# A change to a kernel

A Trainium2 kernel in Tile for eight cores. Each change is traced through the code before it is run; then its result is given, and at the end why.

## The inputs

From the reference program:

~~~python
D_MODEL = 1024
BATCH = 1
SEQ = 1024
DEPTH = 1
CHUNK = 64
D_MIX = D_MODEL
D_POOL = D_MIX // 2
POOL_WINDOWS = (2, 4, 8, 16)
N_POOL_GROUPS = len(POOL_WINDOWS)
POOL_GROUP = D_POOL // N_POOL_GROUPS
D_SGU = D_MIX - D_POOL
SGU_HEADS = 4
SGU_HEAD_DIM = D_SGU // SGU_HEADS
SGU_BLOCK = 128
D_IN = D_POOL + 2 * D_SGU
PEER_HEADS = 8
N_KEYS = 128
N_EXPERTS = N_KEYS * N_KEYS
PEER_TOPK = 16
D_QUERY = 256
D_HALF = D_QUERY // 2
PEER_TOKEN_BLOCK = 128
EPS = 1e-6
kernel_name = "hybrid_pool_sgu_peer_block"
_drawn_inputs = setup_float32
def setup_float32(seed: int = 0) -> dict:
    key = jax.random.key(0)
    ks = jax.random.split(key, 16)
    f32 = jnp.float32
    L, D = DEPTH, D_MODEL
    x = jax.random.normal(ks[0], (BATCH, SEQ, D), f32)
    norm1_g = 1.0 + 0.02 * jax.random.normal(ks[1], (L, D), f32)
    w_in = jax.random.normal(ks[2], (L, D, D_IN), f32) * D ** -0.5
    pool_w = jax.random.normal(ks[3], (L, N_POOL_GROUPS, POOL_GROUP, POOL_GROUP), f32) * POOL_GROUP ** -0.5
    pool_scale = 1.0 + 0.02 * jax.random.normal(ks[4], (L, D_POOL), f32)
    sgu_norm_g = 1.0 + 0.02 * jax.random.normal(ks[5], (L, D_SGU), f32)
    sgu_w = jax.random.normal(ks[6], (L, SGU_HEADS, SGU_BLOCK, SGU_BLOCK), f32) * SGU_BLOCK ** -0.5
    sgu_b = 1.0 + 0.02 * jax.random.normal(ks[7], (L, SGU_HEADS, SGU_BLOCK), f32)
    w_out = jax.random.normal(ks[8], (L, D_MIX, D), f32) * D_MIX ** -0.5
    norm2_g = 1.0 + 0.02 * jax.random.normal(ks[9], (L, D), f32)
    peer_wq = jax.random.normal(ks[10], (L, D, PEER_HEADS * D_QUERY), f32) * D ** -0.5
    peer_keys = jax.random.normal(ks[11], (L, 2, PEER_HEADS, N_KEYS, D_HALF), f32) * D_HALF ** -0.5
    peer_u = jax.random.normal(ks[12], (L, N_EXPERTS, D), f32) * D ** -0.5
    peer_v = jax.random.normal(ks[13], (L, N_EXPERTS, D), f32) * PEER_HEADS ** -0.5
    final_g = 1.0 + 0.02 * jax.random.normal(ks[14], (D,), f32)
    return {"x": x, "norm1_g": norm1_g, "w_in": w_in, "pool_w": pool_w,
            "pool_scale": pool_scale, "sgu_norm_g": sgu_norm_g, "sgu_w": sgu_w,
            "sgu_b": sgu_b, "w_out": w_out, "norm2_g": norm2_g, "peer_wq": peer_wq,
            "peer_keys": peer_keys, "peer_u": peer_u, "peer_v": peer_v,
            "final_g": final_g}
def setup_float32(seed=0):
    import zlib
    import numpy as np
    out = dict(_drawn_inputs(seed))
    spreads = {}
    factors = {'pool_scale': 11.663,
     'sgu_norm_g': 17.765,
     'sgu_b': 16.108,
     'norm2_g': 9.971,
     'final_g': 8.182}
    for name, (base, spread) in spreads.items():
        noise = np.random.default_rng([zlib.crc32(name.encode()), seed]).standard_normal(out[name].shape)
        drawn = base * np.exp(spread * noise) if base else spread * noise
        out[name] = __import__('jax').numpy.asarray(drawn.astype(out[name].dtype))
    for name, factor in factors.items():
        out[name] = (out[name] * factor).astype(out[name].dtype)
    return out
def setup_inputs():
    return {k: jnp.asarray(v).astype(jnp.bfloat16) for k, v in setup_float32(0).items()}
~~~

## The kernel

This version passes the check below. Parts that the changes do not touch are left out, as marked.

~~~python
from contextlib import ExitStack
import numpy as np
import ml_dtypes
import concourse.bass as bass
import concourse.tile as tile
from concourse import mybir
P = 128
ALL = [list(range(8))]
AF = mybir.ActivationFunctionType
OP = mybir.AluOpType
AX = mybir.AxisListType
F32 = mybir.dt.float32
BF = mybir.dt.bfloat16
I32 = mybir.dt.int32
NEG = -3.0e38
WINDOWS = (2, 4, 8, 16)
def input_shard_spec():
    c = ("core_a", "core_b", "hbm")
    return {"peer_wq": (None, None, c), "peer_keys": (None, None, c, None, None)}
def _bands():
    main = np.zeros((8, P, 4, P), np.float32)
    halo = np.zeros((8, 16, 4, P), np.float32)
    for c in range(8):
        for g, w in enumerate(WINDOWS):
            for t in range(P):
                pos = c * P + t
                n = min(pos + 1, w)
                for s in range(t - n + 1, t + 1):
                    if s >= 0:
                        main[c, s, g, t] += 1.0 / n
                    else:
                        halo[c, 16 + s, g, t] += 1.0 / n
                main[c, t, g, t] -= 1.0
    b = ml_dtypes.bfloat16
    return main.reshape(8, P, 512).astype(b), halo.reshape(8, 16, 512).astype(b)
def kernel(tc: tile.TileContext, ins: dict, outs: list) -> None:
    nc = tc.nc
    out = outs[0]
    b16 = ml_dtypes.bfloat16
    x = ins["x"][0]
    w_in, w_out, wq = ins["w_in"][0], ins["w_out"][0], ins["peer_wq"][0]
    u_tab, v_tab = ins["peer_u"][0], ins["peer_v"][0]
    band_np, halo_np = _bands()
    band_d = nc.inline_tensor(band_np, name="band_c")
    bhalo_d = nc.inline_tensor(halo_np, name="bhalo_c")
    ident_d = nc.inline_tensor(np.eye(P, dtype=np.float32).astype(b16), name="ident_c")
    iota_i_d = nc.inline_tensor(np.tile(np.arange(P, dtype=np.int32), (P, 1)), name="iotai_c")
    TB, GT = 16, 32
    NS = 32
    ND = P - NS
    iota_e_d = nc.inline_tensor(
        np.tile(np.repeat(np.arange(P, dtype=np.float32), TB), (P, 1)).astype(b16), name="iotae_c")
    sel_np = np.zeros((P, 8, P), np.float32)
    for s in range(8):
        for r in range(8):
            for a in range(16):
                sel_np[r * 16 + a, s, s * 16 + a] = 1.0
    sel_d = nc.inline_tensor(sel_np.reshape(P, 8 * P).astype(b16), name="sel_c")
    pid = nc.sync.partition_id()
    with (
        tc.sbuf_pool(name="mem", bufs=1) as mem,
        tc.psum_pool(name="ps", bufs=2) as pp,
    ):
        sizes = {F32: 4, I32: 4, BF: 2}
        cursor = {"E1": 152 * 1024, "L1": 168 * 1024, "G": 190 * 1024}
        limit = {"E1": 190 * 1024, "L1": 184 * 1024, "G": 212832}
        def at(off, shape, dt, name):
            return mem.tile(shape, dt, name=name, offset=off)
        def in_(region, shape, dt, name):
            n = int(np.prod(shape[1:])) * sizes[dt]
            off = cursor[region]
            cursor[region] = off + (n + 31) // 32 * 32
            assert cursor[region] <= limit[region], (region, name)
            return mem.tile(shape, dt, name=name, offset=off)
        x_own = in_("E1", [P, 1024], BF, "x_own")
        x_halo = in_("E1", [16, 1024], BF, "x_halo")
        ident = in_("G", [P, P], BF, "ident")
        nc.sync.dma_start(out=ident[:], in_=ident_d[:, :])
        nc.sync.dma_start(out=x_own[:], in_=x[bass.ds(pid * P, P), :])
        nc.sync.dma_start(out=x_halo[:], in_=x[bass.ds((pid * P + 1008) % 1024, 16), :])
        vecs = in_("G", [24, P], BF, "vecs")
        nc.scalar.dma_start(out=vecs[0:8, :], in_=ins["norm1_g"][0].rearrange("(a b) -> a b", b=P))
        nc.scalar.dma_start(out=vecs[8:16, :], in_=ins["norm2_g"][0].rearrange("(a b) -> a b", b=P))
        nc.scalar.dma_start(out=vecs[16:20, :], in_=ins["pool_scale"][0].rearrange("(a b) -> a b", b=P))
        nc.scalar.dma_start(out=vecs[20:24, :], in_=ins["sgu_norm_g"][0].rearrange("(a b) -> a b", b=P))
        w_in_s = at(114688, [P, 8, 1536], BF, "w_in_s")
        for k in range(8):
            nc.sync.dma_start(out=w_in_s[:, k, :], in_=w_in[k * P:(k + 1) * P, :])
        band = in_("E1", [P, 512], BF, "band")
        bhalo = in_("E1", [P, 512], BF, "bhalo")
        nc.gpsimd.memset(bhalo[:], 0.0)
        nc.sync.dma_start(out=band[:], in_=band_d[bass.ds(pid, 1), :, :].rearrange("a p f -> (a p) f"))
        nc.sync.dma_start(out=bhalo[0:16, :], in_=bhalo_d[bass.ds(pid, 1), :, :].rearrange("a p f -> (a p) f"))
        pool_w = in_("E1", [P, 4, P], BF, "pool_w")
        nc.sync.dma_start(out=pool_w[:], in_=ins["pool_w"][0].rearrange("g c d -> c g d"))
        sgu_w = in_("E1", [P, 4, P], BF, "sgu_w")
        nc.sync.dma_start(out=sgu_w[:], in_=ins["sgu_w"][0].rearrange("h i j -> i h j"))
        sgu_b = in_("E1", [P, 512], BF, "sgu_b")
        nc.sync.dma_start(
            out=sgu_b[:], in_=ins["sgu_b"][0].rearrange("h i -> (h i)").unsqueeze(0).to_broadcast([P, 512]))
        w_out_s = at(139264, [P, 8, 1024], BF, "w_out_s")
        w_out_v = w_out.rearrange("(k p) n -> p k n", p=P)
        for k in range(0, 8, 2):
            nc.sync.dma_start(out=w_out_s[:, k:k + 2, :], in_=w_out_v[:, k:k + 2, :])
        xs = in_("E1", [P, 1024], BF, "xs")
        nc.sync.dma_start(out=xs[ND:P, :], in_=ins["norm2_g"][0].unsqueeze(0).to_broadcast([NS, 1024]))
        keys = at(106 * 1024, [P, 2, P], BF, "keys")
        nc.sync.dma_start(out=keys[:], in_=ins["peer_keys"][0, :, 0].rearrange("p k d -> k p d"))
        u_v = u_tab.rearrange("(c i p) d -> c p i d", c=8, p=P)[bass.ds(pid, 1)].rearrange("c p i d -> (c p) i d")
        u_h = [at(16384 * n, [P, 8, 1024], BF, f"u_s{n}") for n in range(2)]
        for i in range(0, 8, 2):
            nc.sync.dma_start(out=u_h[0][:, i:i + 2, :], in_=u_v[:, i:i + 2, :])
        iota_i = in_("G", [P, P], I32, "iota_i")
        mhalf = in_("G", [P, 1], F32, "mhalf")
        nc.gpsimd.memset(mhalf[:], -0.5)
        def rstd_of(ss, n, rows, nm, lo=0):
            ms = in_("G", [P, 1], F32, nm + "_ms")
            nc.vector.tensor_scalar(ms[lo:lo + rows, :], ss, 1.0 / n, 1e-6, OP.mult, OP.add)
            r = in_("G", [P, 1], F32, nm + "_r")
            nc.gpsimd.tensor_tensor(r[lo:lo + rows, :], ms[lo:lo + rows, :], mhalf[lo:lo + rows, :], OP.pow)
            return r[lo:lo + rows, :]
        def keep_warm(n):
            for _ in range(n):
                pw = pp.tile([P, 512], F32, name="pw", tag="g")
                nc.tensor.matmul(pw[:], warm[:, 0:P], warm[:], start=True, stop=True)
        warm = in_("E1", [P, 512], BF, "warm")
        nc.vector.memset(warm[:], 0.0)
        wg = in_("E1", [P, 1], F32, "wg")
        nc.scalar.activation(wg[:], warm[:, 0:1], AF.Gelu_apprx_tanh)
        keep_warm(11)
        pt = pp.tile([P, 1024], BF, name="pt", tag="tr")
        nc.tensor.transpose(pt[:, 0:24], vecs[:], ident[0:24, 0:24])
        vcol = in_("G", [P, 24], F32, "vcol")
        nc.vector.tensor_copy(vcol[:], pt[:, 0:24])
        g1, g2, psc, gsg = vcol[:, 0:8], vcol[:, 8:16], vcol[:, 16:20], vcol[:, 20:24]
        junk = in_("E1", [P, 1024], BF, "junk")
        ss1 = in_("E1", [P, 2], F32, "ss1")
        nc.scalar.activation(junk[:], x_own[:], AF.Square, accum_out=ss1[:, 0:1])
        nc.scalar.activation(junk[0:16, :], x_halo[:], AF.Square, accum_out=ss1[0:16, 1:2])
        r1 = rstd_of(ss1[:, 0:1], 1024.0, P, "n1")
        r1h = in_("E1", [P, 1], F32, "r1h")
        nc.vector.memset(r1h[:], 0.0)
        nc.gpsimd.tensor_copy(r1h[0:16, :], rstd_of(ss1[0:16, 1:2], 1024.0, 16, "n1h"))
        xgT = in_("E1", [P, 8, 144], BF, "xgT")
        pt = pp.tile([P, 1024], BF, name="pt", tag="tr")
        for k in range(8):
            nc.tensor.transpose(pt[:, k * P:(k + 1) * P], x_own[:, k * P:(k + 1) * P], ident[:])
        for k in (0, 4):
            nc.vector.tensor_tensor(
                xgT[:, k:k + 4, 16:144], pt[:, k * P:(k + 4) * P].rearrange("p (k t) -> p k t", t=P),
                g1[:, k:k + 4].unsqueeze(2).to_broadcast([P, 4, P]), OP.mult)
        pt = pp.tile([P, 1024], BF, name="pt", tag="tr")
        for k in range(8):
            nc.tensor.transpose(pt[:, k * 16:(k + 1) * 16], x_halo[:, k * P:(k + 1) * P], ident[0:16, 0:16])
        nc.vector.tensor_tensor(
            xgT[:, :, 0:16], pt[:, 0:128].rearrange("p (k t) -> p k t", t=16),
            g1.unsqueeze(2).to_broadcast([P, 8, 16]), OP.mult)
        keep_warm(4)
        pa = pp.tile([P, 512], F32, name="pa", tag="a")
        pv = pp.tile([P, 512], F32, name="pv", tag="b")
        pu = pp.tile([P, 512], F32, name="pu", tag="a")
        ph = pp.tile([P, 512], F32, name="ph", tag="b")
        for k in range(8):
            st, sto = k == 0, k == 7
            nc.tensor.matmul(pv[:], xgT[:, k, 16:144], w_in_s[:, k, 1024:1536], start=st, stop=sto)
            nc.tensor.matmul(pa[:], xgT[:, k, 16:144], w_in_s[:, k, 0:512], start=st, stop=sto)
            nc.tensor.matmul(pu[:], xgT[:, k, 16:144], w_in_s[:, k, 512:1024], start=st, stop=sto)
            nc.tensor.matmul(ph[:], xgT[:, k, 0:P], w_in_s[:, k, 0:512], start=st, stop=sto)
        wq_s = at(96 * 1024, [P, 8, 256], BF, "wq_s")
        nc.sync.dma_start(out=wq_s[:], in_=wq.rearrange("(k p) n -> p k n", p=P))
        wsT = in_("E1", [P, 4, P], BF, "wsT")
        pt = pp.tile([P, 1024], BF, name="pt", tag="tr")
        for h in range(4):
            nc.tensor.transpose(pt[:, h * P:(h + 1) * P], sgu_w[:, h, :], ident[:])
        nc.vector.tensor_copy(wsT[:].rearrange("p h i -> p (h i)"), pt[:, 0:512])
        nc.vector.memset(wsT[64:128, :, 0:64], 0.0)
        vg = in_("E1", [P, 512], F32, "vg")
        nc.scalar.activation(vg[:], pv[:], AF.Gelu_apprx_tanh, scale=r1)
        st6 = in_("E1", [P, 6], F32, "st6")
        mv = in_("E1", [P, 2], F32, "mv")
        nc.vector.bn_stats(st6[:], vg[:])
        nc.vector.bn_aggr(mv[:], st6[:])
        rv = rstd_of(mv[:, 1:2], 1.0, P, "nv")
        a_s = in_("E1", [P, 512], BF, "a_s")
        ah_s = in_("E1", [P, 512], BF, "ah_s")
        nc.scalar.activation(a_s[:], pa[:], AF.Copy, scale=r1)
        nc.vector.tensor_scalar(ah_s[:], ph[:], r1h[:], None, OP.mult)
        ug = in_("E1", [P, 512], BF, "ug")
        nc.scalar.activation(ug[:], pu[:], AF.Gelu_apprx_tanh, scale=r1)
        abT = in_("E1", [P, 8, P], BF, "abT")
        pd = pp.tile([P, 512], F32, name="pd", tag="a")
        for g in range(4):
            sl = slice(g * P, (g + 1) * P)
            nc.tensor.matmul(pd[:, sl], a_s[:, sl], band[:, sl], start=True, stop=False)
            nc.tensor.matmul(pd[:, sl], ah_s[:, sl], bhalo[:, sl], start=False, stop=True)
        keep_warm(3)
        dT = in_("E1", [P, 512], BF, "dT")
        nc.scalar.copy(dT[:], pd[:])
        py = pp.tile([P, 512], F32, name="py", tag="b")
        for g in range(4):
            sl = slice(g * P, (g + 1) * P)
            nc.tensor.matmul(py[:, sl], pool_w[:, g, :], dT[:, sl], start=True, stop=True)
        keep_warm(4)
        nc.vector.tensor_tensor(
            abT[:, 0:4, :], py[:].rearrange("p (g t) -> p g t", t=P),
            psc.unsqueeze(2).to_broadcast([P, 4, P]), OP.mult)
        vn = in_("E1", [P, 512], BF, "vn")
        nc.vector.tensor_scalar(vn[:], vg[:], mv[:, 0:1], rv, OP.subtract, OP.mult)
        uT = pp.tile([P, 1024], BF, name="pt", tag="tr")
        for h in range(4):
            nc.tensor.transpose(uT[:, h * P:(h + 1) * P], ug[:, h * P:(h + 1) * P], ident[:])
        pg = pp.tile([P, 512], F32, name="pg", tag="a")
        for h in range(4):
            sl = slice(h * P, (h + 1) * P)
            nc.tensor.matmul(pg[:, sl], vn[:, sl], wsT[:, h, :], start=True, stop=True)
        gt = in_("E1", [P, 512], F32, "gt")
        for h in range(4):
            sl = slice(h * P, (h + 1) * P)
            nc.vector.scalar_tensor_tensor(gt[:, sl], pg[:, sl], gsg[:, h:h + 1], sgu_b[:, sl], OP.mult, OP.add)
        nc.vector.tensor_tensor(abT[:, 4:8, :].rearrange("p h t -> p (h t)"), gt[:], uT[:, 0:512], OP.mult)
        h_s = in_("G", [P, 1024], F32, "h_s")
        ss2 = in_("E1", [P, 2], F32, "ss2")
        ph0 = pp.tile([P, 512], F32, name="ph0", tag="a")
        ph1 = pp.tile([P, 512], F32, name="ph1", tag="b")
        for phn, n in ((ph0, 0), (ph1, 1)):
            for k in range(4):
                nc.tensor.matmul(phn[:], abT[:, k, :], w_out_s[:, k, n * 512:(n + 1) * 512], start=k == 0, stop=False)
        for phn, n in ((ph0, 0), (ph1, 1)):
            for k in range(4, 8):
                nc.tensor.matmul(phn[:], abT[:, k, :], w_out_s[:, k, n * 512:(n + 1) * 512], start=False, stop=k == 7)
        for n, phn in enumerate((ph0, ph1)):
            sl = slice(n * 512, (n + 1) * 512)
            nc.vector.tensor_tensor(h_s[:, sl], phn[:], x_own[:, sl], OP.add)
            nc.scalar.activation(junk[:, sl], h_s[:, sl], AF.Square, accum_out=ss2[:, n:n + 1])
        ss2t = in_("E1", [P, 1], F32, "ss2t")
        nc.vector.tensor_tensor(ss2t[:], ss2[:, 0:1], ss2[:, 1:2], OP.add)
        r2 = rstd_of(ss2t[:], 1024.0, P, "n2")
        xb = in_("E1", [P, 1024], BF, "xb")
        xbT = at(104 * 1024, [P, 8, P], BF, "xbT")
        pts = [pp.tile([P, 1024], BF, name="pt", tag="tr") for _ in range(2)]
        nc.vector.tensor_scalar(xb[:, 0:512], h_s[:, 0:512], r2, None, OP.mult)
        nc.scalar.activation(xb[:, 512:1024], h_s[:, 512:1024], AF.Copy, scale=r2)
        for k in range(8):
            nc.tensor.transpose(pts[k // 4][:, k % 4 * P:(k % 4 + 1) * P], xb[:, k * P:(k + 1) * P], ident[:])
        nc.vector.tensor_tensor(
            xbT[:, 0:4, :], pts[0][:, 0:512].rearrange("p (k t) -> p k t", t=P),
            g2[:, 0:4].unsqueeze(2).to_broadcast([P, 4, P]), OP.mult)
        nc.vector.tensor_tensor(xbT[:, 4, :], pts[1][:, 0:P], g2[:, 4:5].to_broadcast([P, P]), OP.mult)
        for k in range(1, 4):
            nc.scalar.activation(xbT[:, 4 + k, :], pts[1][:, k * P:(k + 1) * P], AF.Copy, scale=g2[:, 4 + k:5 + k])
        xs_d = tc.dram_tile([NS, 1024], BF, name="xs_d")
        nc.vector.tensor_tensor(xs[ND:P, :], xb[ND:P, :], xs[ND:P, :], OP.mult)
        xall = at(65536, [P, 8, 8, P], BF, "xall")
        Gsb = [at((96 + 8 * c) * 1024, [P, 8, 16, GT], BF, f"Gs{c}") for c in range(2)]
        Gr = [at((80 + 8 * c) * 1024, [P, 8, 16, GT], BF, f"Gr{c}") for c in range(2)]
# ... lines 256 to 259 left out
        v_s = at(112 * 1024, [P, 16, 1024], BF, "v_s")
        v_v = v_tab.rearrange("(c i p) d -> c p i d", c=8, p=P)[bass.ds(pid, 1)].rearrange("c p i d -> (c p) i d")
        iota_e = in_("L1", [P, P, TB], BF, "iota_e")
        keysT = in_("G", [P, 2, P], BF, "keysT")
        pt = pp.tile([P, 1024], BF, name="pt", tag="tr")
# ... lines 265 to 268 left out
        for p in range(2):
            pt = pp.tile([P, 1024], BF, name="pt", tag="tr")
# ... lines 271 to 275 left out
        for k2 in range(4):
            pk = pp.tile([P, 2, 256], F32, name="pk", tag="a" if k2 % 2 else "b")
            for k in range(2):
                for p in range(2):
                    nc.tensor.matmul(pk[:, k, p * P:(p + 1) * P], wqT[:, p, k2 * 2 + k, :], keysT[:, p, :],
                                     start=True, stop=True)
            eng = nc.scalar.copy if k2 % 2 else nc.vector.tensor_copy
            eng(wk[:, k2 * 2:k2 * 2 + 2, :], pk[:])
        uT_s = at(32 * 1024, [P, 8, 2048], BF, "uT_s")
        def u_transpose(i):
            pt = pp.tile([P, 1024], BF, name="pt", tag="tr")
            for k in range(8):
                nc.tensor.transpose(pt[:, k * P:(k + 1) * P], u_h[i // 8][:, i % 8, k * P:(k + 1) * P], ident[:])
            eng = nc.scalar.copy if i % 3 else nc.vector.tensor_copy
            eng(uT_s[:, :, i * P:(i + 1) * P], pt[:].rearrange("p (k e) -> p k e", e=P))
        for i in range(8):
            u_transpose(i)
        with tc.collective(replica_groups=ALL, shared_outs=[xall[:], lT[:], Gr[0][:], Gr[1][:]], sems=4) as cc:
            sems = list(cc.sems)
            inc = cc.remote_dma_broadcast_einops(
                xall[:].rearrange("p r k t -> p r (k t)"), xbT[:].rearrange("p k t -> p (k t)"),
                remote_sem=sems[0], repeat="R p f -> S p R f")
            cc.wait_inc(sems[0], inc, acquire=[xall[:]])
            def after_exchange(dst):
                nc.gpsimd.tensor_copy(dst, xall[0:1, 0:dst.shape[1], 0, 0:2])
            after_exchange(iota_i[0:1, 0:4].rearrange("p (a b) -> p a b", b=2).bitcast(BF)[:, :, 0:2])
            after_exchange(u_h[1][0:1, 0:8:2, 0:2])
            after_exchange(iota_e[0:1, 0:1, 0:2])
            after_exchange(v_s[0:1, 0:16:4, 0:2])
            after_exchange(sel[0:1, 0:1, 0:2])
            after_exchange(fg[0:1, 0:2].unsqueeze(1))
            nc.sync.dma_start(out=xs_d[:, :], in_=xs[ND:P, :])
            nc.sync.dma_start(out=iota_i[:], in_=iota_i_d[:, :])
            for i in range(0, 8, 2):
                nc.sync.dma_start(out=u_h[1][:, i:i + 2, :], in_=u_v[:, 8 + i:10 + i, :])
            nc.sync.dma_start(out=iota_e[:].rearrange("p a b -> p (a b)"), in_=iota_e_d[:, :])
            for i in range(0, 16, 4):
                nc.sync.dma_start(out=v_s[:, i:i + 4, :], in_=v_v[:, i:i + 4, :])
            nc.sync.dma_start(out=sel[:].rearrange("p a b -> p (a b)"), in_=sel_d[:, :])
            nc.sync.dma_start(out=fg[:], in_=ins["final_g"][:].unsqueeze(0).to_broadcast([P, 1024]))
            sc = at(156 * 1024, [P, 16, P], F32, "sc")
            s2b = [in_("L1", [P, P], F32, f"s2_{n}") for n in range(2)]
            t16 = in_("L1", [P, 8, 2, 16], F32, "t16")
            for q4 in range(4):
                pq = pp.tile([P, 512], F32, name="pq", tag="a" if q4 % 2 else "b")
# ... lines 321 to 324 left out
                nc.vector.scalar_tensor_tensor(
                    sc[:, q4 * 4:(q4 + 1) * 4, :].bitcast(I32), pq[:].bitcast(I32).rearrange("p (a b) -> p a b", b=P),
                    -128, iota_i[:].unsqueeze(1).to_broadcast([P, 4, P]), OP.bitwise_and, OP.bitwise_or)
                for j in range(4):
                    hp = q4 * 4 + j
                    h, p = hp // 2, hp % 2
                    s2 = s2b[j % 2]
                    nc.vector.max(t16[:, h, p, 0:8], sc[:, hp, :])
                    nc.vector.match_replace(s2[:], t16[:, h, p, 0:8], sc[:, hp, :], NEG)
                    nc.vector.max(t16[:, h, p, 8:16], s2[:])
            for i in range(8, 16):
                u_transpose(i)
            k2b = [in_("L1", [P, 54], F32, f"k2_{n}") for n in range(2)]
            ii = in_("L1", [P, 8, 2, 16], I32, "ii")
            nc.vector.tensor_scalar(ii[:, :, 0, :], t16[:, :, 0, :].bitcast(I32), 127, 7,
                                    OP.bitwise_and, OP.logical_shift_left)
            nc.vector.tensor_scalar(ii[:, :, 1, :], t16[:, :, 1, :].bitcast(I32), 127, None, OP.bitwise_and)
            mx = in_("L1", [P, 8], F32, "mx")
            nc.vector.scalar_tensor_tensor(mx[:], t16[:, :, 0, 0], 1.0, t16[:, :, 1, 0], OP.add, OP.add)
            t1m = in_("L1", [P, 8, 16], F32, "t1m")
            nc.vector.tensor_tensor(t1m[:], t16[:, :, 0, :], mx[:].unsqueeze(2).to_broadcast([P, 8, 16]), OP.subtract)
            cv = at(164 * 1024, [P, 8, 54], F32, "cv")
            ci = at(164 * 1024 + 1792, [P, 8, 54], I32, "ci")
# ... lines 348 to 379 left out
            pt = pp.tile([P, 1024], BF, name="pt", tag="tr")
# ... lines 381 to 389 left out
            def u_block(b):
                i, hf = b // 2, b % 2
                pz = pp.tile([P, 512], F32, name="pz", tag="a" if hf else "b")
                for k in range(8):
                    nc.tensor.matmul(pz[:, 0:4 * ND], uT_s[:, k, i * P:(i + 1) * P],
                                     xall[:, hf * 4:hf * 4 + 4, k, 0:ND], start=k == 0, stop=k == 7)
                nc.scalar.activation(act_h[i // 8][:, i % 8, hf * 4:hf * 4 + 4, :],
                                     pz[:, 0:4 * ND].rearrange("p (r t) -> p r t", t=ND), AF.Gelu_apprx_tanh)
# ... lines 398 to 402 left out
            def gate_hots(g, parts=(0, 1, 2)):
# ... lines 404 to 406 left out
                A, B = AB[g]
                def bc(j):
                    return lT[:, j, g * TB:(g + 1) * TB].unsqueeze(1).to_broadcast([P, P, TB])
                if 0 in parts:
# ... lines 411 to 415 left out
            def gate_sums(g, half):
                A, B = AB[g]
                c, o = g // 2, g % 2 * TB
                if o == 0 and half == 0:
                    Gs[c] = Gsb[c] if c < 2 else at(96 * 1024, [P, 8, 16, GT], BF, "Gs2")
                for t4 in range(half * TB // 2, (half + 1) * TB // 2, 4):
                    pgm = pp.tile([P, 4, P], F32, name="pgm", tag="g")
                    for t in range(4):
                        nc.tensor.matmul(pgm[:, t, :], B[:, :, t4 + t], A[:, :, t4 + t], start=True, stop=True)
                    nc.scalar.copy(
                        Gs[c][:].rearrange("p s i t -> p (s i) t")[:, :, o + t4:o + t4 + 4],
                        pgm[:].rearrange("p t f -> p f t"))
            def send_gates(cc, sem, c):
                inc = cc.remote_dma_broadcast_einops(
                    Gr[c][:].rearrange("p r i t -> p r (i t)"), Gs[c][:].rearrange("p s i t -> p s (i t)"),
                    remote_sem=sem, rearrange="R p S f -> S p R f")
                cc.wait_inc(sem, inc, acquire=[Gr[c][:]])
# ... lines 433 to 436 left out
            ysp = pp.tile([P, 8, 64], F32, name="ysp", tag="tr")
# ... lines 438 to 443 left out
            UG, VR = {}, {}
            gone = set()
            def row(kind, t, held):
                off = free[kind].pop(0)
                held[t] = (at(off * 1024, [P, 1024], BF, f"{kind}r{t}"), off)
                return held[t][0]
            def release(kind, held, t):
                freed.append((kind, held[t][1]))
            def fetch_x(t):
                if t < NS:
                    nc.sync.dma_start(out=xq[t % 4][:].rearrange("(q r) d -> q r d", r=32)[:, 0, :],
                                      in_=xs_d[t:t + 1, :].to_broadcast([4, 1024]))
            freed = []
            def fetch(upto):
                while True:
                    if len(VR) <= min(upto, NS - 1) and free["v"]:
# ... lines 460 to 471 left out
                freed.clear()
            def tick(t):
                if 0 <= t - 2 < NS:
                    e = slice(t - 2, t - 1)
# ... lines 476 to 502 left out
            W = {}
            def weigh(s, n):
                if n == 0:
                    W[s] = at((144 + 4 * (s % 2)) * 1024, [P, 16, 8, 16], BF, f"W{s}")
                c, o = s * 16 // GT, s * 16 % GT
                isl = slice(n * 8, (n + 1) * 8)
                nc.vector.tensor_tensor(
                    W[s][:, isl], act_h[n][:, :, :, s * 16:(s + 1) * 16],
                    Gr[c][:, :, isl, o:o + 16].rearrange("p r i t -> p i r t"), OP.mult)
# ... lines 512 to 537 left out
        with tc.collective(
# ... lines 539 to 541 left out
            def finish_quarter(q):
                lo = q * 32
                rows = slice(lo, lo + 32)
                if q == 3:
# ... lines 546 to 549 left out
                    f0 = pp.tile([P, 1024], BF, name="pt", tag="tr")
# ... lines 551 to 553 left out
                else:
                    f0 = pp.tile([P, 512], F32, name="f0", tag="g")
                    f1 = pp.tile([P, 512], F32, name="f1", tag="g")
                for e in range(2 if q < 3 else 0):
                    for n, fn in enumerate((f0, f1)):
                        if (q, e) != (2, 1):
                            nc.tensor.matmul(fn[:], sel[:, 2 * q + e, :], Yr[2 * q + e][:, n * 512:(n + 1) * 512],
                                             start=e == 0, stop=e == 1)
                if q != 2:
                    yield
                fs = in_("G", [P, 2], F32, f"fs{q}")
                fj = at(184 * 1024, [P, 1024], BF, f"fj{q}")
                for n, fn in enumerate((f0, f1)):
                    sl = slice(n * 512, (n + 1) * 512)
                    if q == 2:
                        nc.tensor.matmul(fn[:], sel[:, 5, :], Yr5[n][:], start=False, stop=True)
                    nc.vector.tensor_tensor(h_s[rows, sl], fn[rows, :], h_s[rows, sl], OP.add)
                    nc.scalar.activation(fj[rows, sl], h_s[rows, sl], AF.Square, accum_out=fs[rows, n:n + 1])
                yield
                ft = in_("G", [P, 1], F32, f"ft{q}")
                nc.vector.tensor_tensor(ft[rows, :], fs[rows, 0:1], fs[rows, 1:2], OP.add)
                r3 = rstd_of(ft[rows, :], 1024.0, 32, f"nf{q}", lo=lo)
                yield
                nc.vector.scalar_tensor_tensor(fin[rows, :], h_s[rows, :], r3, fg[rows, :], OP.mult, OP.mult)
                inc = cc.remote_dma_broadcast_einops(
                    fall[rows, :, :], fin[rows, :], remote_sem=sems[7 + q], repeat="R p f -> S p R f")
                cc.wait_inc(sems[7 + q], inc, acquire=[fall[rows, :, :]])
                yield
                nc.sync.dma_start(
                    out=out[0].rearrange("(r p) d -> p r d", r=8)[rows, :, :], in_=fall[rows, :, :])
            YS = {}
            def send_partial(s):
                inc = cc.remote_dma_broadcast_einops(
                    Yr[s][:], YS[s][:], remote_sem=sems[1 + s], rearrange="R (S a) d -> S (R a) d")
                cc.wait_inc(sems[1 + s], inc, acquire=[Yr[s][:]])
            fin_at = {11: 0, 19: 1, 20: 3}
            running = []
            Y = {}
            for vb in range(24):
# ... lines 593 to 618 left out
                if qd == 0:
                    Y[s] = (pp.tile([P, 512], F32, name="y0", tag="a"), pp.tile([P, 512], F32, name="y1", tag="b"))
# ... lines 621 to 652 left out
~~~

## The check

Each version is built for the chip and then run in the instruction-level simulator with its race detector on. The run must end, and the outputs must be finite and agree with the reference within bounds. A version can fail by a data race, a semaphore race, a deadlock, NaN or inf, wrong values, a read of memory that it has not written, or a refusal by the build. The simulator fills memory that was never written with NaN and refuses most reads of bytes that still belong to an earlier tile. Tile gives a tile its slot at its first write; tiles of one tag take their slots in the order in which the code first writes them, while other ready work may be reordered; a deadlock over slots is found when the kernel is built. The race detector takes semaphore waits and drains, with what follows from them, as order. Queue order serves between TensorE's matmuls and transposes, except in the row-tile case below; on another engine it does not order a compute instruction's write after an earlier compute instruction's read, whatever the distance. It also counts as data races, when nothing orders them, two engines on one PSUM bank and 32-partition quadrant, reads included; two matmuls from different row tiles of one tiling mode into one bank and quadrant; and two Pool instructions in which different Q7 cores both read or both write the same 16 partitions, the cores being counted from each operand's start partition. A wait on an engine's compute instruction covers its earlier compute instructions. Most reads of SBUF or PSUM bytes last written under another tensor's name are refused, padding included.

## Change 1, to the kernel above

~~~diff
--- before.py
+++ after.py
@@ -19,7 +19,7 @@
     return {"peer_wq": (None, None, c), "peer_keys": (None, None, c, None, None)}
 def _bands():
     main = np.zeros((8, P, 4, P), np.float32)
-    halo = np.zeros((8, 16, 4, P), np.float32)
+    halo = np.zeros((8, 16, 4, 16), np.float32)
     for c in range(8):
         for g, w in enumerate(WINDOWS):
             for t in range(P):
@@ -32,7 +32,7 @@
                         halo[c, 16 + s, g, t] += 1.0 / n
                 main[c, t, g, t] -= 1.0
     b = ml_dtypes.bfloat16
-    return main.reshape(8, P, 512).astype(b), halo.reshape(8, 16, 512).astype(b)
+    return main.reshape(8, P, 512).astype(b), halo.reshape(8, 16, 64).astype(b)
 def kernel(tc: tile.TileContext, ins: dict, outs: list) -> None:
     nc = tc.nc
     out = outs[0]
@@ -56,7 +56,6 @@
             for a in range(16):
                 sel_np[r * 16 + a, s, s * 16 + a] = 1.0
     sel_d = nc.inline_tensor(sel_np.reshape(P, 8 * P).astype(b16), name="sel_c")
-    pid = nc.sync.partition_id()
     with (
         tc.sbuf_pool(name="mem", bufs=1) as mem,
         tc.psum_pool(name="ps", bufs=2) as pp,
@@ -75,49 +74,59 @@
         x_own = in_("E1", [P, 1024], BF, "x_own")
         x_halo = in_("E1", [16, 1024], BF, "x_halo")
         ident = in_("G", [P, P], BF, "ident")
-        nc.sync.dma_start(out=ident[:], in_=ident_d[:, :])
-        nc.sync.dma_start(out=x_own[:], in_=x[bass.ds(pid * P, P), :])
-        nc.sync.dma_start(out=x_halo[:], in_=x[bass.ds((pid * P + 1008) % 1024, 16), :])
+        w_in_s = at(114688, [P, 3, 8, 512], BF, "w_in_s")
+        w_in_v = w_in.rearrange("(k p) (c n) -> p c k n", p=P, n=512)
+        def load_w_in(c, k, n):
+            nc.sync.dma_start(out=w_in_s[:, c, k:k + n, :], in_=w_in_v[:, c, k:k + n, :])
         vecs = in_("G", [24, P], BF, "vecs")
+        load_w_in(2, 0, 2)
+        nc.scalar.dma_start(out=ident[:], in_=ident_d[:, :])
         nc.scalar.dma_start(out=vecs[0:8, :], in_=ins["norm1_g"][0].rearrange("(a b) -> a b", b=P))
         nc.scalar.dma_start(out=vecs[8:16, :], in_=ins["norm2_g"][0].rearrange("(a b) -> a b", b=P))
         nc.scalar.dma_start(out=vecs[16:20, :], in_=ins["pool_scale"][0].rearrange("(a b) -> a b", b=P))
         nc.scalar.dma_start(out=vecs[20:24, :], in_=ins["sgu_norm_g"][0].rearrange("(a b) -> a b", b=P))
-        w_in_s = at(114688, [P, 8, 1536], BF, "w_in_s")
-        for k in range(8):
-            nc.sync.dma_start(out=w_in_s[:, k, :], in_=w_in[k * P:(k + 1) * P, :])
+        pid = nc.sync.partition_id()
+        nc.sync.dma_start(out=x_own[:], in_=x[bass.ds(pid * P, P), :])
+        nc.sync.dma_start(out=x_halo[:], in_=x[bass.ds((pid * P + 1008) % 1024, 16), :])
+        for k in range(2, 8, 2):
+            load_w_in(2, k, 2)
+        sgu_w = in_("E1", [P, 4, P], BF, "sgu_w")
+        nc.sync.dma_start(out=sgu_w[:], in_=ins["sgu_w"][0].rearrange("h (a r) j -> (h a) r j", r=4))
+        for k in range(0, 8, 2):
+            load_w_in(0, k, 2)
         band = in_("E1", [P, 512], BF, "band")
-        bhalo = in_("E1", [P, 512], BF, "bhalo")
+        bhalo = in_("E1", [P, 64], BF, "bhalo")
         nc.gpsimd.memset(bhalo[:], 0.0)
         nc.sync.dma_start(out=band[:], in_=band_d[bass.ds(pid, 1), :, :].rearrange("a p f -> (a p) f"))
         nc.sync.dma_start(out=bhalo[0:16, :], in_=bhalo_d[bass.ds(pid, 1), :, :].rearrange("a p f -> (a p) f"))
         pool_w = in_("E1", [P, 4, P], BF, "pool_w")
         nc.sync.dma_start(out=pool_w[:], in_=ins["pool_w"][0].rearrange("g c d -> c g d"))
-        sgu_w = in_("E1", [P, 4, P], BF, "sgu_w")
-        nc.sync.dma_start(out=sgu_w[:], in_=ins["sgu_w"][0].rearrange("h i j -> i h j"))
+        for k in range(0, 8, 2):
+            load_w_in(1, k, 2)
         sgu_b = in_("E1", [P, 512], BF, "sgu_b")
         nc.sync.dma_start(
             out=sgu_b[:], in_=ins["sgu_b"][0].rearrange("h i -> (h i)").unsqueeze(0).to_broadcast([P, 512]))
         w_out_s = at(139264, [P, 8, 1024], BF, "w_out_s")
         w_out_v = w_out.rearrange("(k p) n -> p k n", p=P)
-        for k in range(0, 8, 2):
-            nc.sync.dma_start(out=w_out_s[:, k:k + 2, :], in_=w_out_v[:, k:k + 2, :])
-        xs = in_("E1", [P, 1024], BF, "xs")
-        nc.sync.dma_start(out=xs[ND:P, :], in_=ins["norm2_g"][0].unsqueeze(0).to_broadcast([NS, 1024]))
+        for n in range(2):
+            for k in range(0, 8, 4):
+                nc.sync.dma_start(out=w_out_s[:, k:k + 4, n * 512:(n + 1) * 512],
+                                  in_=w_out_v[:, k:k + 4, n * 512:(n + 1) * 512])
         keys = at(106 * 1024, [P, 2, P], BF, "keys")
         nc.sync.dma_start(out=keys[:], in_=ins["peer_keys"][0, :, 0].rearrange("p k d -> k p d"))
+        wq_s = at(96 * 1024, [P, 8, 256], BF, "wq_s")
+        nc.sync.dma_start(out=wq_s[:], in_=wq.rearrange("(k p) n -> p k n", p=P))
+        xs = in_("E1", [P, 1024], BF, "xs")
         u_v = u_tab.rearrange("(c i p) d -> c p i d", c=8, p=P)[bass.ds(pid, 1)].rearrange("c p i d -> (c p) i d")
         u_h = [at(16384 * n, [P, 8, 1024], BF, f"u_s{n}") for n in range(2)]
-        for i in range(0, 8, 2):
+        EARLY = 6
+        for i in range(0, EARLY, 2):
             nc.sync.dma_start(out=u_h[0][:, i:i + 2, :], in_=u_v[:, i:i + 2, :])
+        nc.sync.dma_start(out=xs[ND:P, :], in_=ins["norm2_g"][0].unsqueeze(0).to_broadcast([NS, 1024]))
         iota_i = in_("G", [P, P], I32, "iota_i")
-        mhalf = in_("G", [P, 1], F32, "mhalf")
-        nc.gpsimd.memset(mhalf[:], -0.5)
-        def rstd_of(ss, n, rows, nm, lo=0):
-            ms = in_("G", [P, 1], F32, nm + "_ms")
-            nc.vector.tensor_scalar(ms[lo:lo + rows, :], ss, 1.0 / n, 1e-6, OP.mult, OP.add)
+        def rstd_of(ms, rows, nm, lo=0, eps=1e-6):
             r = in_("G", [P, 1], F32, nm + "_r")
-            nc.gpsimd.tensor_tensor(r[lo:lo + rows, :], ms[lo:lo + rows, :], mhalf[lo:lo + rows, :], OP.pow)
+            nc.gpsimd.tensor_scalar(r[lo:lo + rows, :], ms, eps, -0.5, OP.add, OP.pow)
             return r[lo:lo + rows, :]
         def keep_warm(n):
             for _ in range(n):
@@ -135,12 +144,12 @@
         g1, g2, psc, gsg = vcol[:, 0:8], vcol[:, 8:16], vcol[:, 16:20], vcol[:, 20:24]
         junk = in_("E1", [P, 1024], BF, "junk")
         ss1 = in_("E1", [P, 2], F32, "ss1")
-        nc.scalar.activation(junk[:], x_own[:], AF.Square, accum_out=ss1[:, 0:1])
-        nc.scalar.activation(junk[0:16, :], x_halo[:], AF.Square, accum_out=ss1[0:16, 1:2])
-        r1 = rstd_of(ss1[:, 0:1], 1024.0, P, "n1")
+        nc.scalar.activation(junk[:], x_own[:], AF.Square, scale=1.0 / 32, accum_out=ss1[:, 0:1])
+        nc.scalar.activation(junk[0:16, :], x_halo[:], AF.Square, scale=1.0 / 32, accum_out=ss1[0:16, 1:2])
+        r1 = rstd_of(ss1[:, 0:1], P, "n1")
         r1h = in_("E1", [P, 1], F32, "r1h")
         nc.vector.memset(r1h[:], 0.0)
-        nc.gpsimd.tensor_copy(r1h[0:16, :], rstd_of(ss1[0:16, 1:2], 1024.0, 16, "n1h"))
+        nc.gpsimd.tensor_copy(r1h[0:16, :], rstd_of(ss1[0:16, 1:2], 16, "n1h"))
         xgT = in_("E1", [P, 8, 144], BF, "xgT")
         pt = pp.tile([P, 1024], BF, name="pt", tag="tr")
         for k in range(8):
@@ -158,21 +167,19 @@
         keep_warm(4)
         pa = pp.tile([P, 512], F32, name="pa", tag="a")
         pv = pp.tile([P, 512], F32, name="pv", tag="b")
+        ph = pp.tile([P, 512], F32, name="ph", tag="b")
         pu = pp.tile([P, 512], F32, name="pu", tag="a")
-        ph = pp.tile([P, 512], F32, name="ph", tag="b")
-        for k in range(8):
-            st, sto = k == 0, k == 7
-            nc.tensor.matmul(pv[:], xgT[:, k, 16:144], w_in_s[:, k, 1024:1536], start=st, stop=sto)
-            nc.tensor.matmul(pa[:], xgT[:, k, 16:144], w_in_s[:, k, 0:512], start=st, stop=sto)
-            nc.tensor.matmul(pu[:], xgT[:, k, 16:144], w_in_s[:, k, 512:1024], start=st, stop=sto)
-            nc.tensor.matmul(ph[:], xgT[:, k, 0:P], w_in_s[:, k, 0:512], start=st, stop=sto)
-        wq_s = at(96 * 1024, [P, 8, 256], BF, "wq_s")
-        nc.sync.dma_start(out=wq_s[:], in_=wq.rearrange("(k p) n -> p k n", p=P))
+        for c, pzs in ((2, (pv,)), (0, (pa, ph)), (1, (pu,))):
+            for k in range(8):
+                for pz in pzs:
+                    lhs = xgT[:, k, 0:P] if pz is ph else xgT[:, k, 16:144]
+                    nc.tensor.matmul(pz[:], lhs, w_in_s[:, c, k, :], start=k == 0, stop=k == 7)
         wsT = in_("E1", [P, 4, P], BF, "wsT")
         pt = pp.tile([P, 1024], BF, name="pt", tag="tr")
-        for h in range(4):
-            nc.tensor.transpose(pt[:, h * P:(h + 1) * P], sgu_w[:, h, :], ident[:])
-        nc.vector.tensor_copy(wsT[:].rearrange("p h i -> p (h i)"), pt[:, 0:512])
+        for r in range(4):
+            nc.tensor.transpose(pt[:, r * P:(r + 1) * P], sgu_w[:, r, :], ident[:])
+        nc.vector.tensor_copy(wsT[:].rearrange("p h (a r) -> p r h a", r=4),
+                              pt[:, 0:512].rearrange("p (r h a) -> p r h a", r=4, h=4))
         nc.vector.memset(wsT[64:128, :, 0:64], 0.0)
         vg = in_("E1", [P, 512], F32, "vg")
         nc.scalar.activation(vg[:], pv[:], AF.Gelu_apprx_tanh, scale=r1)
@@ -180,7 +187,7 @@
         mv = in_("E1", [P, 2], F32, "mv")
         nc.vector.bn_stats(st6[:], vg[:])
         nc.vector.bn_aggr(mv[:], st6[:])
-        rv = rstd_of(mv[:, 1:2], 1.0, P, "nv")
+        rv = rstd_of(mv[:, 1:2], P, "nv")
         a_s = in_("E1", [P, 512], BF, "a_s")
         ah_s = in_("E1", [P, 512], BF, "ah_s")
         nc.scalar.activation(a_s[:], pa[:], AF.Copy, scale=r1)
@@ -191,8 +198,10 @@
         pd = pp.tile([P, 512], F32, name="pd", tag="a")
         for g in range(4):
             sl = slice(g * P, (g + 1) * P)
-            nc.tensor.matmul(pd[:, sl], a_s[:, sl], band[:, sl], start=True, stop=False)
-            nc.tensor.matmul(pd[:, sl], ah_s[:, sl], bhalo[:, sl], start=False, stop=True)
+            nc.tensor.matmul(pd[:, sl], a_s[:, sl], band[:, sl], start=g == 0, stop=False)
+        for g in range(4):
+            nc.tensor.matmul(pd[:, g * P:g * P + 16], ah_s[:, g * P:(g + 1) * P], bhalo[:, g * 16:(g + 1) * 16],
+                             start=False, stop=g == 3)
         keep_warm(3)
         dT = in_("E1", [P, 512], BF, "dT")
         nc.scalar.copy(dT[:], pd[:])
@@ -222,24 +231,22 @@
         ss2 = in_("E1", [P, 2], F32, "ss2")
         ph0 = pp.tile([P, 512], F32, name="ph0", tag="a")
         ph1 = pp.tile([P, 512], F32, name="ph1", tag="b")
-        for phn, n in ((ph0, 0), (ph1, 1)):
-            for k in range(4):
-                nc.tensor.matmul(phn[:], abT[:, k, :], w_out_s[:, k, n * 512:(n + 1) * 512], start=k == 0, stop=False)
-        for phn, n in ((ph0, 0), (ph1, 1)):
-            for k in range(4, 8):
-                nc.tensor.matmul(phn[:], abT[:, k, :], w_out_s[:, k, n * 512:(n + 1) * 512], start=False, stop=k == 7)
         for n, phn in enumerate((ph0, ph1)):
             sl = slice(n * 512, (n + 1) * 512)
-            nc.vector.tensor_tensor(h_s[:, sl], phn[:], x_own[:, sl], OP.add)
-            nc.scalar.activation(junk[:, sl], h_s[:, sl], AF.Square, accum_out=ss2[:, n:n + 1])
-        ss2t = in_("E1", [P, 1], F32, "ss2t")
-        nc.vector.tensor_tensor(ss2t[:], ss2[:, 0:1], ss2[:, 1:2], OP.add)
-        r2 = rstd_of(ss2t[:], 1024.0, P, "n2")
+            nc.tensor.matmul(phn[:], ident[:], x_own[:, sl], start=True, stop=False)
+            for k in range(8):
+                nc.tensor.matmul(phn[:], abT[:, k, :], w_out_s[:, k, sl], start=False, stop=k == 7)
+            nc.scalar.activation(junk[:, sl], phn[:], AF.Square, scale=1.0 / 32, accum_out=ss2[:, n:n + 1])
+            nc.vector.tensor_copy(h_s[:, sl], phn[:])
+            if n == 0:
+                ms2 = in_("E1", [P, 1], F32, "ms2")
+                nc.vector.tensor_scalar(ms2[:], ss2[:, 0:1], 1e-6, None, OP.add)
+        r2 = rstd_of(ss2[:, 1:2], P, "n2", eps=ms2[:])
         xb = in_("E1", [P, 1024], BF, "xb")
         xbT = at(104 * 1024, [P, 8, P], BF, "xbT")
         pts = [pp.tile([P, 1024], BF, name="pt", tag="tr") for _ in range(2)]
         nc.vector.tensor_scalar(xb[:, 0:512], h_s[:, 0:512], r2, None, OP.mult)
-        nc.scalar.activation(xb[:, 512:1024], h_s[:, 512:1024], AF.Copy, scale=r2)
+        nc.scalar.activation(xb[:, 512:1024], ph1[:], AF.Copy, scale=r2)
         for k in range(8):
             nc.tensor.transpose(pts[k // 4][:, k % 4 * P:(k % 4 + 1) * P], xb[:, k * P:(k + 1) * P], ident[:])
         nc.vector.tensor_tensor(
@@ -249,7 +256,6 @@
         for k in range(1, 4):
             nc.scalar.activation(xbT[:, 4 + k, :], pts[1][:, k * P:(k + 1) * P], AF.Copy, scale=g2[:, 4 + k:5 + k])
         xs_d = tc.dram_tile([NS, 1024], BF, name="xs_d")
-        nc.vector.tensor_tensor(xs[ND:P, :], xb[ND:P, :], xs[ND:P, :], OP.mult)
         xall = at(65536, [P, 8, 8, P], BF, "xall")
         Gsb = [at((96 + 8 * c) * 1024, [P, 8, 16, GT], BF, f"Gs{c}") for c in range(2)]
         Gr = [at((80 + 8 * c) * 1024, [P, 8, 16, GT], BF, f"Gr{c}") for c in range(2)]
@@ -288,7 +294,7 @@
                 nc.tensor.transpose(pt[:, k * P:(k + 1) * P], u_h[i // 8][:, i % 8, k * P:(k + 1) * P], ident[:])
             eng = nc.scalar.copy if i % 3 else nc.vector.tensor_copy
             eng(uT_s[:, :, i * P:(i + 1) * P], pt[:].rearrange("p (k e) -> p k e", e=P))
-        for i in range(8):
+        for i in range(EARLY):
             u_transpose(i)
         with tc.collective(replica_groups=ALL, shared_outs=[xall[:], lT[:], Gr[0][:], Gr[1][:]], sems=4) as cc:
             sems = list(cc.sems)
@@ -296,9 +302,11 @@
                 xall[:].rearrange("p r k t -> p r (k t)"), xbT[:].rearrange("p k t -> p (k t)"),
                 remote_sem=sems[0], repeat="R p f -> S p R f")
             cc.wait_inc(sems[0], inc, acquire=[xall[:]])
+            nc.gpsimd.tensor_tensor(xs[ND:P, :], xb[ND:P, :], xs[ND:P, :], OP.mult)
             def after_exchange(dst):
                 nc.gpsimd.tensor_copy(dst, xall[0:1, 0:dst.shape[1], 0, 0:2])
             after_exchange(iota_i[0:1, 0:4].rearrange("p (a b) -> p a b", b=2).bitcast(BF)[:, :, 0:2])
+            after_exchange(u_h[0][0:1, EARLY:8:2, 0:2])
             after_exchange(u_h[1][0:1, 0:8:2, 0:2])
             after_exchange(iota_e[0:1, 0:1, 0:2])
             after_exchange(v_s[0:1, 0:16:4, 0:2])
@@ -306,8 +314,8 @@
             after_exchange(fg[0:1, 0:2].unsqueeze(1))
             nc.sync.dma_start(out=xs_d[:, :], in_=xs[ND:P, :])
             nc.sync.dma_start(out=iota_i[:], in_=iota_i_d[:, :])
-            for i in range(0, 8, 2):
-                nc.sync.dma_start(out=u_h[1][:, i:i + 2, :], in_=u_v[:, 8 + i:10 + i, :])
+            for i in range(EARLY, 16, 2):
+                nc.sync.dma_start(out=u_h[i // 8][:, i % 8:i % 8 + 2, :], in_=u_v[:, i:i + 2, :])
             nc.sync.dma_start(out=iota_e[:].rearrange("p a b -> p (a b)"), in_=iota_e_d[:, :])
             for i in range(0, 16, 4):
                 nc.sync.dma_start(out=v_s[:, i:i + 4, :], in_=v_v[:, i:i + 4, :])
@@ -332,7 +340,7 @@
                     nc.vector.max(t16[:, h, p, 0:8], sc[:, hp, :])
                     nc.vector.match_replace(s2[:], t16[:, h, p, 0:8], sc[:, hp, :], NEG)
                     nc.vector.max(t16[:, h, p, 8:16], s2[:])
-            for i in range(8, 16):
+            for i in range(EARLY, 16):
                 u_transpose(i)
             k2b = [in_("L1", [P, 54], F32, f"k2_{n}") for n in range(2)]
             ii = in_("L1", [P, 8, 2, 16], I32, "ii")
@@ -562,17 +570,19 @@
                 if q != 2:
                     yield
                 fs = in_("G", [P, 2], F32, f"fs{q}")
+                ft = in_("G", [P, 1], F32, f"ft{q}")
                 fj = at(184 * 1024, [P, 1024], BF, f"fj{q}")
                 for n, fn in enumerate((f0, f1)):
                     sl = slice(n * 512, (n + 1) * 512)
                     if q == 2:
                         nc.tensor.matmul(fn[:], sel[:, 5, :], Yr5[n][:], start=False, stop=True)
                     nc.vector.tensor_tensor(h_s[rows, sl], fn[rows, :], h_s[rows, sl], OP.add)
-                    nc.scalar.activation(fj[rows, sl], h_s[rows, sl], AF.Square, accum_out=fs[rows, n:n + 1])
+                    nc.scalar.activation(fj[rows, sl], h_s[rows, sl], AF.Square, scale=1.0 / 32,
+                                         accum_out=fs[rows, n:n + 1])
+                    if n == 0:
+                        nc.vector.tensor_scalar(ft[rows, :], fs[rows, 0:1], 1e-6, None, OP.add)
                 yield
-                ft = in_("G", [P, 1], F32, f"ft{q}")
-                nc.vector.tensor_tensor(ft[rows, :], fs[rows, 0:1], fs[rows, 1:2], OP.add)
-                r3 = rstd_of(ft[rows, :], 1024.0, 32, f"nf{q}", lo=lo)
+                r3 = rstd_of(fs[rows, 1:2], 32, f"nf{q}", lo=lo, eps=ft[rows, :])
                 yield
                 nc.vector.scalar_tensor_tensor(fin[rows, :], h_s[rows, :], r3, fg[rows, :], OP.mult, OP.mult)
                 inc = cc.remote_dma_broadcast_einops(
~~~

### Trace

**1. Diff in order.**
- `_bands`: halo width 128 becomes 16, so `bhalo_c` is [8,16,64].
- `pid` is taken later; `ident` moves to the scalar queue; `w_in_s` becomes [P,3,8,512], loaded by column block.
- `sgu_w` is loaded as "(h a) r j" and earlier; `bhalo` is [P,64]; `w_out_s` loads split by column half; `wq_s` loads earlier; `xs` is allocated and loaded later; only chunks 0–5 of `u_h[0]` load early.
- `rstd_of`: one Pool `tensor_scalar` (add, pow); `mhalf` and the `_ms` tiles go; Square takes scale 1/32.
- Projection loop: tags a (`pa`, `pu`) and b (`pv`, `ph`), block by block.
- `wsT`: permuted evacuation. `pd`: one start per bank, halo on 16 columns.
- `ph0`/`ph1`: residual added by an identity matmul; `ms2`; half of `xb` from `ph1`.
- The `xs` product moves to Pool inside the collective; one more `after_exchange`; later u loads and transposes.
- `finish_quarter`: `ft` is formed after n = 0, `eps=ft`.

**2. Halo band.** The branch `halo[c, 16 + s, g, t]` needs s < 0, hence t < n-1 ≤ 15. The largest t is 14 (w = 16), inside width 16. Reshape gives 4·16 = 64, and `bhalo[:, g*16:(g+1)*16]` selects group g. Rows 16–127 come from `nc.gpsimd.memset(bhalo[:], 0.0)`; rows 0–15 are then overwritten by the DMA, an overlap of one tile that Tile orders. No column is lost.

**3. w_in.** The tile holds 3·8·512·2 = 24576 bytes: 114688 to 139264, where `w_out_s` starts. Block 2 loads k = 0–1 before `pid`, then 2, 4, 6; blocks 0 and 1 load 0, 2, 4, 6. All 24 pieces are written. Block 2 is columns 1024–1535 for `pv`, block 0 is 0–511 for `pa`/`ph`, block 1 is 512–1023 for `pu`, the old pairing. `pid` is first used by the `x_own` load, after its new line.

**4. PSUM slots in the projections.** First writes come as `pv`(b), `pa`(a), `ph`(b), `pu`(a); two slots per tag hold all four. Then `pd` takes `pa`'s slot after `a_s`, `py` takes `pv`'s after `vg`, `pg` takes `pu`'s after `ug`, `ph0` takes `pd`'s after `dT`, and `ph1` takes `ph`'s after `ah_s`. Each release precedes the need and depends on nothing later. No slot cycle.

**5. sgu_w.** Partition is h·32+a, row i = 4a+r. In DRAM the h stride is 16384 = 32·512, so (h a) is one stride. Transpose r puts column r·128+h·32+a into `pt`. The copy reads "p (r h a)" and writes `wsT` at h, 4a+r. Sample: h = 1, i = 6 gives a = 1, r = 2, column 256+32+1 = 289, which is sgu_w[1,6,:]. Correct. The operand has three free dims; the `wsT[64:128, :, 0:64]` memset still follows.

**6. Does one start for `pd` lose partial sums?** Band g=0 has start and clears the bits of the whole 2 KiB bank on all four quadrants. Bands 1–3 find clear bits on their disjoint columns and overwrite. Halo g then adds on columns g·128 to +15, whose bits are set. The Trainium skill's PSUM page gives this idiom, first flag only on the first matmul in the bank, with disjoint columns. It fails if g=0 runs after g=1; but all four bands become ready together from one `a_s` and one `band`, are issued in code order, and TensorE matmuls complete in program order. The only reader, `nc.scalar.copy(dT[:], pd[:])`, covers all writes. Sums stand.

**7. rstd.** Square with scale 1/32 sums h²/1024, the mean square. Pool computes (ms + 1e-6)^-0.5. Input, output and pointer scalar are F32 SBUF with equal start partitions, so no PSUM reaches Pool. For n2: `ms2` = first half + 1e-6, then `ss2[:,1:2]` + `ms2`. For "nv" the variance enters directly, formerly multiplied by 1.0. Pool neighbours: r1 on 128 partitions and n1h on 0–15 both give partitions 0–15 to core 0, as does the copy to `r1h`.

**8. Residual and `ph1`.** `ident.T @ x_own` has start=True, then k = 0–7 accumulate with stop at 7. `w_out_s` halves: k 0–3 and 4–7 for each n, all loaded. Readers of one bank are ACT Square, DVE copy and, for `ph1`, ACT Copy into `xb`. Could ACT and DVE collide? Tile serialises a same-bank pair of two engines within a tensor, reads included. `ph1` stays live until `xb`; the later b tiles `pk` at k2 = 0 and 2 take `py`'s slot and then `ph1`'s, and `xb` needs neither.

**9. E1 offsets, since `xb` and `xs` live longer.** In bytes: `x_own` 155648, `x_halo` 157696, `sgu_w` 159744, `band` 160768, `bhalo` 161792, `pool_w` 161920, `sgu_b` 162944, `xs` 163968–166016. Continuing through `warm`, `wg`, `junk`, `ss1`, `r1h`, `xgT`, `wsT`, `vg`, `st6`, `mv`, `a_s`, `ah_s`, `ug`, `abT`, `dT`, `vn`, `gt`, `ss2`, `ms2`, `xb` is 183904–185952. The limit is 194560.

`iota_e` is 172032–176128 if first in L1; neither `xs` nor `xb` meets it. `sc` is 159744–167936 and covers `xs`, but its first write comes after `xs_d` has read `xs` in the code, so the slot waits for that DMA. The printed L1 tiles, counted from 168K, reach about 180192, below `xb`. The homes of `wqT`, `wk`, `sel`, `lT`, `fg` are left out, so an overlap with `xb` there is neither shown nor excluded.

**10. Pool product on `xs`.** `xs[ND:P, :]` is first written by the `norm2_g` DMA, then multiplied in place by `xb[ND:P, :]`: SBUF bf16, partitions 96–127 for all operands. Counted from start partition 96, cores 0 and 1 do the work, while the earlier r2 instruction used cores 6 and 7 on 96–127. Is it ordered? `xb` waits on r2 through DVE and ACT, and the product waits on `xb`, so a semaphore chain closes it. The following `after_exchange` copies touch partition 0 only. A later Pool instruction that depends on `sc` also lies behind `xs_d`, hence behind the product. `nc.sync.dma_start(out=xs_d[:, :], in_=xs[ND:P, :])` follows its writer.

**11. Late u chunks.** `u_h[0][0:1, 6:8:2, 0:2]` has shape [1,1,2], matched by `xall[0:1, 0:1, 0, 0:2]`. The DMAs run i = 6, 8, …, 14: i=6 fills `u_h[0][:,6:8]`, i=8 fills `u_h[1][:,0:2]`, i=14 fills `u_h[1][:,6:8]`. Transposes 0–5 precede the collective; 6–15 follow and read loaded bytes. `uT_s` gets all 16 column blocks before `u_block`.

**12. finish_quarter** (partly left out). `ft` and `fs` are separate G tiles; `ft` is written after n=0's Square, and `rstd_of` adds `fs[rows, 1:2]`. Rows start at 0, 32, 64, 96 in every operand. The yields keep their places. G loses `mhalf` and the `_ms` tiles, so it shrinks.

**13. Weighing.** No printed line leads to a failure. The riskiest new access is the late read of `xb` and `xs` on Pool; it is closed by the offsets of step 9 and by the `sc` write following the `xs_d` DMA. What remains is the unprinted placements near `xb`. The forecast is a pass.

Verdict before the run: it passes the check (chance of passing: 80 in 100).

### Result

The version was refused by the build.

~~~text
AssertionError: tensor_scalar on nc.gpsimd: op0=add and op1=pow must each be one of bypass, add, subtract, mult, max, min, is_equal, is_gt, is_ge, is_le, is_lt, the Pool engine's TENSOR_SCALAR op set (neuron-cc: NCC_IXCG966 "Instruction engine check failed (Pool)"; a bit-vector op pair is a Vector-engine-only form there, NCC_IBIR766). not_equal and the bit-vector ops run on nc.vector.tensor_scalar; divide, pow, mod and abs_max on neither engine's tensor_scalar
~~~

## Trying a fix

The build refuses a Pool `tensor_scalar` whose pair is `op0=add` and `op1=pow`: the message lists the ops the form accepts, and `pow` is not among them on Pool or on Vector. The line is the new `nc.gpsimd.tensor_scalar(r[lo:lo + rows, :], ms, eps, -0.5, OP.add, OP.pow)` in `rstd_of`; the change fused the epsilon sum and the power there and dropped `mhalf`. Before it, the power was a Pool `tensor_tensor` against `mhalf`, which built and passed. Step 7 checks only arithmetic and operands. A repair has to supply (ms + eps)^-0.5 without `pow` in a `tensor_scalar`. All five calls, n1, n1h, nv, n2 and nf, go through this helper, so mending it mends each. The addition is a listed op and stays on Pool, which keeps the chain on one engine.

~~~diff
--- before.py
+++ after.py
@@ -125,7 +125,11 @@
         nc.sync.dma_start(out=xs[ND:P, :], in_=ins["norm2_g"][0].unsqueeze(0).to_broadcast([NS, 1024]))
         iota_i = in_("G", [P, P], I32, "iota_i")
+        mhalf = in_("G", [P, 1], F32, "mhalf")
+        nc.gpsimd.memset(mhalf[:], -0.5)
         def rstd_of(ms, rows, nm, lo=0, eps=1e-6):
             r = in_("G", [P, 1], F32, nm + "_r")
-            nc.gpsimd.tensor_scalar(r[lo:lo + rows, :], ms, eps, -0.5, OP.add, OP.pow)
+            me = in_("G", [P, 1], F32, nm + "_ms")
+            nc.gpsimd.tensor_scalar(me[lo:lo + rows, :], ms, eps, None, OP.add)
+            nc.gpsimd.tensor_tensor(r[lo:lo + rows, :], me[lo:lo + rows, :], mhalf[lo:lo + rows, :], OP.pow)
             return r[lo:lo + rows, :]
         def keep_warm(n):
~~~

Only `add` remains in the Pool `tensor_scalar`, and `pow` returns to the form that built before. `mhalf` and the `_ms` tiles take as many G bytes as in the passing kernel. Sum and power start on the same partition, so the same Q7 cores serve both, and Tile orders them. The remaining risk is a fault the refusal hid: `xb` is now read inside the collective, and some placements near it are left out. A pass is more likely than not. Chance of passing: 77 in 100.

The patched version passed the check.

The run confirms that the refused op pair was the only fault that the check finds, and that the left-out placements near `xb` are sound for it; the patched version was not run on a chip. The patch cures the fault. It gives up the fused instruction and the saved `mhalf` and `_ms` tiles, but keeps the chain on Pool. The sum could also stand on VectorE, as it did before.

## Why change 1 failed

The rule that decides is the builder's, and the message states it: each op of a `tensor_scalar` has to be in that form's own set. Before the change, Pool's power was a `tensor_tensor` with its exponent in a tile, and the multiply-add was a VectorE `tensor_scalar`, so no `tensor_scalar` carried `pow`. Moving the fused line to VectorE would not have helped.

On a chip. The build refuses this version, so no program exists and nothing reaches a chip.

The trace in hindsight. Step 7 went wrong. It wrote "Pool computes (ms + 1e-6)^-0.5" and then checked dtype, memory, start partitions and the cores of the Pool neighbours; that the form accepts the op was assumed. No printed line before the change uses `OP.pow` in a `tensor_scalar`. A tile kept solely to hold the exponent marked legality as an open question; the exact list needs the builder's rule.

Steps 9 and 10 hold: the first write of `sc` comes later in code order than the `xs_d` DMA, and the chain through `xb` orders the r2 instruction before the product on `xs`, though their cores are counted from different start partitions. Step 13 ranked the layout as the remaining risk and left out operation legality; the patched version passed with the placements of `xs` and `xb` unchanged. The shrinking of G in step 12 does not carry over to it, since `mhalf` and the `_ms` tiles are back.

To carry over. When a change moves an ALU op into another instruction form, here `pow` from `tensor_tensor` into `tensor_scalar`, check that op against that form's own op set on the engine that is to run it, Pool or VectorE, as well as the operands' dtype, memory and partitions.
